# A change to a kernel

A Trainium2 kernel in raw Bass. Each change is traced through the code before it is run; then its result is given, and at the end why.

## The inputs

From the reference program:

~~~python
D_MODEL = 1024
BATCH = 1
SEQ = 512
DEPTH = 2
A_HEADS = 4
A_HEAD_DIM = 64
A_WIDTH = A_HEADS * 2 * A_HEAD_DIM
Q_BLOCK = 128
B_WIDTH = 512
B_GROUPS = 4
B_GROUP_DIM = B_WIDTH // B_GROUPS
B_CHUNK = 128
C_HEADS = 8
C_HEAD_DIM = 64
C_WIDTH = C_HEADS * C_HEAD_DIM
C_PATTERNS = ((128, 1), (512, 4), (2048, 16))
C_BLOCK = 128
N_BRANCH = 3
BRANCH_WIDTH = 512
IN_COLS = 4 * A_WIDTH + 3 * B_WIDTH + 4 * C_WIDTH + N_BRANCH * D_MODEL
ROPE_THETA = 500000.0
ROPE_FRAC = 4
EPS = 1e-6
HEAD_DIM = 64
GROUP_HEADS = 4
GROUP_WIDTH = GROUP_HEADS * HEAD_DIM
N_GROUPS = 4
MIX_WIDTH = N_GROUPS * GROUP_WIDTH
BLOCK = 128
NEG_INF = -1e30
FOX_H = GROUP_HEADS
FOX_BIAS_INIT = 3.0
MLA_H = GROUP_HEADS
MLA_Q_RANK = D_MODEL // 4
MLA_KV_RANK = D_MODEL // 8
MLA_NOPE = HEAD_DIM
MLA_ROPE = HEAD_DIM // 2
MLA_V = HEAD_DIM
ROPE_THETA_2 = 10000.0
SB_H = GROUP_HEADS
SWA_H = GROUP_HEADS
SWA_KV_H = 2
WINDOW = 128
D_FF = ((8 * D_MODEL + 767) // 768) * 256
ALPHA = (2.0 * DEPTH) ** 0.25
def setup_inputs(seed=0):
    out = dict(first_inputs(seed))
    for name, value in second_inputs(seed + 1).items():
        if name != "x":
            out[name + "_2"] = value
    return out
def setup_inputs(seed=0):
    import zlib
    import numpy as np
    out = dict(_drawn_inputs(seed))
    spreads = {}
    factors = {'lam_k1': 2.705,
     'lam_q2': 2.928,
     'subln_g': 3.949,
     'sgu_ln_g': 7.19,
     'sgu_ln_b': 8.0,
     'fox_b_f_2': 64.0,
     'mla_g_q_2': 8.0,
     'mla_g_kv_2': 7.242,
     'swa_sinks_2': 7.216,
     'mix_g_2': 5.257}
    for name, (base, spread) in spreads.items():
        noise = np.random.default_rng([zlib.crc32(name.encode()), seed]).standard_normal(out[name].shape)
        drawn = base * np.exp(spread * noise) if base else spread * noise
        out[name] = __import__('jax').numpy.asarray(drawn.astype(out[name].dtype))
    for name, factor in factors.items():
        out[name] = (out[name] * factor).astype(out[name].dtype)
    return out
~~~

## The kernel

This version passes the check below. Parts that the changes do not touch are left out, as marked.

~~~python
import math
from contextlib import ExitStack
import concourse.bass as bass
from concourse import mybir
F32 = mybir.dt.float32
F32R = mybir.dt.float32r
I32 = mybir.dt.int32
ALU = mybir.AluOpType
ACT = mybir.ActivationFunctionType
AX = mybir.AxisListType
DEPTH = 2
SEQ = 512
D = 1024
P = 128
NB = SEQ // P
KD = D // P
# ... lines 17 to 23 left out
HD = 64
# ... lines 25 to 32 left out
N_A = 4
# ... lines 34 to 62 left out
P1_NORM, P1_SUBLN, P1_LAM, P1_INIT, P1_KEEP = 0, 8, 9, 9 + 4 * HD, 10 + 4 * HD
# ... lines 64 to 67 left out
COLS = max(P1_COLS, P2_COLS)
# ... lines 69 to 76 left out
    def wait(self, value=None):
        self.eng.wait_ge(self.sem, self.n if value is None else value)
TOTAL1 = {"unit_done": B1_UNITS, "tile_out0": 20 + 3 * KD, "tile_out1": 20 + 3 * KD, "tok_ready": 3 * (NB - 1), "tok_out": 2 * NB,
          "r_ready": 16, "r_out": 16, "rot_loaded0": 64 * N_ATT, "rot_loaded1": 64 * N_ATT, "qk_ready": 2 * N_ATT, "qk_placed": 96 * N_ATT,
          "scores_ready": 64, "max_ready": 64, "probs_ready": 64, "probs_normed": 32, "t_ready": 48, "t_out": 48,
          "pv_done": 32, "o_out": N_ATT, "sq_ready": N_A, "rs_ready": N_A, "z_ready": 4 + N_ATT, "v_ready": NB,
          "vb_ready": 2 * NB, "y_ready": 12, "merged": KD, "stat_ready": 1, "lam_exp": 2,
          "sq_parts": N_A}
# ... lines 85 to 91 stand in the diff
          "seven_split": 7 * PAIRS * SEVEN_PARTS, "last_cast": LAST_UNITS, "last_split": LAST_UNITS}
class Counts:
    def __init__(self, names, stage):
        self.names, self.ones, self.twos = names, min(stage, DEPTH), max(stage - DEPTH, 0)
    def __call__(self, sem, value):
        name = self.names.get(sem.num, "")
        return self.ones * TOTAL1.get(name, 0) + self.twos * TOTAL2.get(name, 0) + value
def program(nc, x_in, pos_in, const_in, mask_in, swa_in, rope2_in, col_in, w_in, row1_in,
            row2_in, out):
    ctx = ExitStack()
    with ctx:
        base = nc.sbuf_base
        top = [(base + 31) // 32 * 32]
        addr = {}
        def sb(name, shape, dt=F32, at=None):
            size = 4
            for s in shape[1:]:
                size *= s
            offset = top[0] if at is None else at
            addr[name] = offset
            if at is None:
                top[0] += (size + 31) // 32 * 32
            return nc.alloc_sbuf_tensor_at(name, shape, dt, offset=offset)
        names = {}
        def sem(name):
            made = ctx.enter_context(nc.semaphore(name))
# ... lines 118 to 128 left out
        mult = sb("mult", [P, SEQ])
# ... lines 130 to 143 left out
        sz = [sb(f"sz{i}", [P, SEQ]) for i in range(2)]
        z_t = sb("z_t", [P, SEQ])
        nrm = sb("nrm", [P, SEQ])
        rope_a = sb("rope_a", [P, SEQ])
        rope_b = sb("rope_b", [P, SEQ])
        ytmp = sb("ytmp", [P, SEQ])
# ... lines 150 to 153 left out
        colp = sb("colp", [P, COLS])
# ... lines 155 to 158 left out
        gain_diag = [sb("gain_diag0", [P, KD, P], at=addr["act_hi"]), sb("gain_diag1", [P, KD, P], at=addr["sz0"])]
        hn1 = [sb(f"hn1_{tb}", [P, D], at=addr["act_hi"] + 4 * D * tb) for tb in range(NB)]
        ln_row = sb("ln_row", [P, 2 * D], at=addr["pn0"])
        high = 10 * 4 * SEQ
# ... lines 163 to 173 left out
        cq_t = [sb(f"cq_t{i}", [P, SEQ], at=addr[name]) for i, name in enumerate(("mult", "vs0"))]
# ... lines 175 to 191 left out
        ps = [ctx.enter_context(nc.psum_tensor(f"bank{i}", [P, SEQ], F32)) for i in range(8)]
        PT, S, T, R, O = ps[0:2], ps[2:4], ps[4:6], ps[6], ps[7]
# ... lines 194 to 197 left out
        q_two = [[act_hi[:, 10 + m, :] for m in range(2)], [sb("q_two", [P, SEQ], F32R, at=addr["qs1"]), ext_r[0]]]
        k_two = [[act_lo[:, 10 + m, :] for m in range(2)], ext_r[1:3]]
        k_lo = [[sb(f"k_lo{2 * i + m}", [P, SEQ], F32R, at=at) for m, at in enumerate(pair)]
                for i, pair in enumerate(((addr["ks0"], addr["ks1"]), (addr["rope_b"], addr["const"] + 4 * C_SEL)))]
        q_lo = sb("q_lo", [P, SEQ], F32R, at=addr["qs0"])
# ... lines 203 to 208 stand in the diff
        sp_low = [sb(f"sp_low{i}", [P, SEQ], F32R, at=addr[name]) for i, name in enumerate(("rope_a", "ext3", "pn0", "pn1"))]
        sp_high = [act_hi[:, 4 + i, :] for i in range(4)]
        sum_high, sum_low = [act_lo[:, 4 + m, :] for m in range(2)], [act_lo[:, 6 + m, :] for m in range(2)]
        ident = const[:, C_IDENT:C_IDENT + P]
# ... lines 213 to 220 left out
        x_loaded = [sem(f"x_loaded{tb}") for tb in range(NB)]
# ... lines 222 to 244 left out
        gain_diag_ready = sem("gain_diag_ready")
# ... lines 246 to 257 left out
        r_ready = sem("r_ready")
# ... lines 259 to 261 left out
        qk_ready = sem("qk_ready")
# ... lines 263 to 265 left out
        probs_ready = sem("probs_ready")
        probs_normed = sem("probs_normed")
        t_ready = sem("t_ready")
        t_out = sem("t_out")
        pv_done = sem("pv_done")
        o_out = sem("o_out")
        sq_ready = sem("sq_ready")
        rs_ready = sem("rs_ready")
# ... lines 274 to 276 left out
        y_ready = sem("y_ready")
# ... lines 278 to 282 left out
        sb_scores = sem("sb_scores")
        sb_masked = sem("sb_masked")
# ... lines 285 to 290 left out
        sq_parts = sem("sq_parts")
# ... lines 292 to 307 left out
        dve_step = sem("dve_step")
        act_step = sem("act_step")
        final_ready = sem("final_ready")
# ... lines 311 to 381 left out
        def entry_transpose(pe, e, tb, src, halves=(0, 1)):
# ... lines 383 to 395 left out
        def entry_hi(act, e, tb, halves=(0, 1)):
# ... lines 397 to 399 left out
        def entry_lo(dve, e, tb, halves=(0, 1)):
# ... lines 401 to 409 left out
        def rms_scale(dve, e, tb, cols=slice(0, D), ready=norm_in):
# ... lines 411 to 425 left out
        def ln_scale(dve, i, tb, cols=slice(0, D)):
            dve.wait_ge(ln_ready, NB * i + tb + 1)
            return nc.vector.scalar_tensor_tensor(out=x[:, tb, cols], in0=hn[tb][:, cols], scalar=small[:, 20 + tb:21 + tb],
                                                  in1=ln_row[:, D:2 * D][:, cols], op0=ALU.mult, op1=ALU.add)
# ... lines 430 to 441 left out
        def tile_part(pe, n, b, before, ks, kt=KD, mov=None, at=0, done=unit_done):
# ... lines 443 to 454 left out
        def tile_columns(pe, e, n, b, before, part):
            cols = slice(2 * P * part, 2 * P * part + 2 * P)
# ... lines 457 to 474 left out
        def tok_block(n, j, tb, kts, st_hi, st_lo, banks=TOK):
            wh = hi_of(n).rearrange("p (k c) -> p k c", c=SEQ)
            wl = lo_of(n).rearrange("p (k c) -> p k c", c=SEQ)
            cols = slice(tb * P, (tb + 1) * P)
# ... lines 479 to 482 left out
        def tok_unit(pe, n0, j, units, kts, st_hi, st_lo, before, banks=TOK):
# ... lines 484 to 495 left out
        def tok_group_by_block(pe, n0, units, kts, st_hi, st_lo, before, operand, after, banks=TOK):
# ... lines 497 to 501 left out
        def tok_rest_by_block(pe, n0, units, kts, st_hi, st_lo, after, banks=TOK):
# ... lines 503 to 525 left out
        LAST = N_ATT - 1
# ... lines 527 to 538 left out
            return (tile, f) if f <= LAST else None
# ... lines 540 to 548 stand in the diff
        def banks1(a, qb):
            return PT if (a, qb) == (LAST, NB - 1) else S
        JOINED1 = range(N_A, LAST)
        GROUPS1 = []
        for a in range(N_ATT):
# ... lines 554 to 559 stand in the diff
            return (a, 1) if qb == 0 and a in JOINED1 else (a, qb)
        def columns1(a, qb):
            return slice(P, 3 * P) if second1(a, qb) else slice(0, (qb + 1) * P)
# ... lines 563 to 608 left out
        LATE = {0: "wv", 2: "cq", 4: "ckv", 7: "uv0", 10: "uv1", 11: "e1", 14: "sv0", 18: "sv1", 19: "e3",
# ... lines 610 to 613 left out
        rot2 = {"kr": rope_b, "qr": nrm}
        STACK = 3 * 32
        qr_two, kr_two = [act_hi[:, 4 + j, :] for j in range(4)], act_lo[:, 4, :]
        qr_hi, qr_lo = act_lo[:, 5, :], act_lo[:, 6, :]
# ... lines 618 to 624 stand in the diff
        vw_t = ext[3][:, :].rearrange("p (b c) -> p b c", c=P)
        DEST = {"wq0": wq_t[0], "wq1": wq_t[1], "wk": wk_t, "ckv": ckv_t, "cq0": cq_t[0], "cq1": cq_t[1],
# ... lines 627 to 682 left out
        def step_before(a, qb, steps=1):
# ... lines 684 to 687 left out
        def sync_program(sp):
# ... lines 689 to 711 left out
                sp.dma_start(raw_of(n), w_in[stored_at(n), :, :]).then_inc(last_loaded[i], 16)
# ... lines 713 to 719 stand in the diff
            load(3)
            sp.dma_start(colp[:, P1_SUBLN:COLS], col_in[0, :, P1_SUBLN:COLS]).then_inc(cols_loaded, 16)
# ... lines 722 to 845 left out
        def split_to(dve, n):
            for u in range(split_units[0], min(n, UNITS - 1) + 1):
# ... lines 848 to 850 left out
                elif u in TURN:
                    dve.wait_ge(hi_cast, TURN[u] + 1)
                    nc.vector.tensor_tensor(lo_of(u), raw_of(u), hi_of(u).bitcast(F32), ALU.subtract) \
# ... lines 854 to 862 stand in the diff
                act.wait_ge(gain_summed, 2 * layer + c + 1)
                nc.scalar.activation(gain_row[:, SEQ * c:SEQ * (c + 1)], T[c][:, :], ACT.Copy).then_inc(gain_ready, 1)
        def gain_diagonal(dve, layer):
            if layer:
# ... lines 867 to 875 stand in the diff
                if j % 2 == 0:
# ... lines 877 to 880 left out
                    last.then_inc(unit_done, 1)
# ... lines 882 to 894 stand in the diff
                for tb in range(1, NB):
# ... lines 896 to 946 left out
            def sum_squares(a):
                pe.wait_ge(sq_ready, at(sq_ready, a + 1))
                pe.wait_ge(r_out, at(r_out, R1["sum", a]))
                nc.tensor.matmul(R[:, :], ones_r[:, :], act_hi[:, 9, :], start=True, stop=False)
                nc.tensor.matmul(R[:, :], ones_r[:, :], sq_lo[:, :], start=False, stop=True).then_inc(r_ready, 1)
            def scores(a, qb):
                u, nk = 8 * a + 2 * qb, (qb + 1) * P
                i, bank, block_q = a % 2, banks1(a, qb), slice(qb * P, (qb + 1) * P)
# ... lines 955 to 978 left out
            def pv(a, qb):
# ... lines 980 to 983 left out
                cols = slice(qb * P, (qb + 1) * P)
# ... lines 985 to 1027 left out
            def late(a, qb):
# ... lines 1029 to 1084 left out
                    entry_transpose(pe, e + 1, tb - 1, hn_of(e + 1, tb - 1)[:, :] if layer + 1 < DEPTH else x[:, tb - 1, :])
# ... lines 1086 to 1091 stand in the diff
                nc.scalar.activation(small[:, 6:8], small[:, 4:6], ACT.Exp).then_inc(lam_exp, 1)
            def first_rms(tb):
                act.wait_ge(x_loaded[tb], 16)
# ... lines 1095 to 1306 left out
        def vector_block1(dve, st, layer):
            at, n0, e = Counts(names, layer), layer * B1_UNITS, ENTRY1[layer]
            def residual(tb, c=1):
                if layer:
                    tok_wait(dve, at(tok_ready, (NB - 1) * (c - 2)), tb, n0)
                    cols = slice(c * SEQ, (c + 1) * SEQ)
                    nc.vector.tensor_tensor(x[:, tb, cols], x[:, tb, cols], TOK[tb][:, :], ALU.add).then_inc(tok_out, 1)
# ... lines 1314 to 1415 left out
            def rotate(tile, f):
# ... lines 1417 to 1429 left out
                if which:
# ... lines 1431 to 1436 left out
                    last.then_inc(qk_ready, 1)
                else:
                    nc.vector.tensor_tensor(q_lo[:, :], rope_a[:, :], two[0][:, :].bitcast(F32), ALU.subtract) \
                      .then_inc(qk_ready, 1)
# ... lines 1441 to 1447 stand in the diff
            def silu_z(f):
                dve.wait_ge(z_ready, at(z_ready, 4 + f + 1))
                b = head_unit("z", f) % 2
                nc.vector.scalar_tensor_tensor(out=sz[f % 2][:, :], in0=z_t[:, :], scalar=1.0, in1=PT[b][:, :],
                                               op0=ALU.add, op1=ALU.mult).then_inc(tile_out[b], 1)
            def normalise(a, qb):
# ... lines 1454 to 1459 stand in the diff
                if a < N_A:
                    st.wait(st(nc.vector.tensor_scalar(small[:, 41:42], small[:, 41:42], small[:, 8:9], None, ALU.mult)))
                    st.wait(st(nc.vector.tensor_scalar(prob[1][:, own], prob[1][:, own], small[:, 41:42], None, ALU.mult)))
                    nc.vector.scalar_tensor_tensor(out=pn[0][:, own], in0=prob[0][:, own], scalar=small[:, 40:41],
                                                   in1=prob[1][:, own], op0=ALU.mult, op1=ALU.subtract) \
                      .then_inc(probs_normed, 1)
                else:
                    st.wait(st(nc.vector.tensor_scalar(pn[0][:, own], prob[0][:, own], small[:, 40:41], None, ALU.mult)))
                    nc.vector.tensor_scalar(pn[1][:, own], prob[1][:, own], small[:, 41:42], None, ALU.mult) \
                      .then_inc(probs_normed, 1)
            def split_squares(a):
                dve.wait_ge(sq_parts, at(sq_parts, a + 1))
                st.wait(st(nc.vector.tensor_copy(act_hi[:, 9, :], nrm[:, :])))
                nc.vector.tensor_tensor(sq_lo[:, :], nrm[:, :], act_hi[:, 9, :].bitcast(F32), ALU.subtract).then_inc(sq_ready, 1)
            def epilogue(a, finish=True):
                z = head_unit("z", a)
                dve.wait_ge(tile_out[z % 2], at(tile_out[z % 2], before1(z) + 1))
                if a < N_A:
                    dve.wait_ge(rs_ready, at(rs_ready, a + 1))
                    st.wait(st(nc.vector.tensor_tensor(rope_a[:, :], ext[0][:, :], nrm[:, :], ALU.mult)))
                    st.wait(st(nc.vector.scalar_tensor_tensor(out=ytmp[:, :], in0=rope_a[:, :], scalar=small[:, 9:10],
                                                              in1=sz[a % 2][:, :], op0=ALU.mult, op1=ALU.mult)))
                else:
                    dve.wait_ge(pv_done, at(pv_done, 4 * a + 4))
                    nc.vector.scalar_tensor_tensor(out=ytmp[:, :], in0=O[:, :], scalar=0.5, in1=sz[a % 2][:, :],
                                                   op0=ALU.mult, op1=ALU.mult).then_inc(o_out, 1)
                    dve.wait_ge(o_out, at(o_out, a + 1))
                if finish:
                    split_y(a if a < N_A else 8 + a - N_A)
            rotate("q", 0)
            split_to(dve, n0 + B1_HEADS + 3)
            rotate("k", 0)
# ... lines 1492 to 1499 stand in the diff
                    if (a, qb) == (0, 0):
# ... lines 1501 to 1517 stand in the diff
            total, term = ytmp[:, :], rope_a[:, :]
            for mm in range(KD):
                if mm == 0 and layer + 1 < DEPTH:
                    gain_diagonal(dve, layer + 1)
                for i in range(3):
# ... lines 1523 to 1528 left out
                    if i:
                        st.wait(st(nc.vector.tensor_tensor(total, total, term, ALU.add)))
# ... lines 1531 to 1542 left out
        def tensor_block2(pe, layer):
# ... lines 1544 to 1558 left out
            def v_transpose(name):
                tile_wait(name)
                r_free(name)
# ... lines 1562 to 1577 stand in the diff
                if KIND[a] == FOX:
                    pe.wait_ge(gate_ready, at(gate_ready, 1))
                elif KIND[a] == MLA:
                    pe.wait_ge(qk_ready, at(qk_ready, 2))
# ... lines 1582 to 1603 left out
            def scores(a, qb):
# ... lines 1605 to 1609 left out
                S = [bank[:, columns(a, qb)] for bank in banks(a, qb)]
# ... lines 1611 to 1681 left out
            def sb_pv(a, j):
# ... lines 1683 to 1690 left out
                last.then_inc(pv_done, 1)
            def step_scores(step):
                (sb_scores_of if is_sb(step) else scores)(*divmod(step, NB))
            def between(step):
                if is_sb(step):
                    sb_between(*divmod(step, NB))
                else:
                    probs_transpose(*divmod(step, NB), 0)
                    probs_transpose(*divmod(step, NB), 1)
            def weighted_v(step):
                (sb_pv if is_sb(step) else pv)(*divmod(step, NB))
            def fill(step, half):
# ... lines 1703 to 1714 stand in the diff
                return tok_block(n0 + B2_WO + j, j, tb, KD, act_hi, act_lo, WO_BANKS[0])
# ... lines 1716 to 1765 left out
            pe.wait_ge(y_ready, at(y_ready, 6))
            split_wait(pe, n0 + B2_WO + 2)
# ... lines 1768 to 1774 stand in the diff
            for tb in range(NB):
                if tb == NB - 1:
                    pe.wait_ge(r_out, at(r_out, R2["e7"] + 1))
                last = tok_block(n0 + B2_WO + 3, 0, tb, KD, act_hi, act_lo, WO_BANKS[1])
            last.then_inc(unit_done, 1)
            pe.wait_ge(y_ready, at(y_ready, 8))
# ... lines 1781 to 1799 left out
            def seven_products(h):
                for q, (a, bank) in enumerate(SEVEN):
                    for p in range(PAIRS):
# ... lines 1803 to 1805 left out
                        high, low = hi_slot(at(seven_split, k)), seven_source(q, p, down_lo, sum_lo)
# ... lines 1807 to 1843 left out
        def scalar_block2(act, st, layer):
# ... lines 1845 to 1931 left out
            def sb_weights(a, j):
                lo, w = (NB - 1 - j) * P, w_of(a, j)
                for m in range(2):
                    act.wait_ge(sb_cum, at(sb_cum, w + m + 1))
                    act.wait_ge(pv_done, at(pv_done, NB * a + j - 1))
                    nc.scalar.activation(sb_weights_at(j)[m][:, lo:SEQ], banks(a, j)[m][:, lo:SEQ], ACT.Exp) \
                      .then_inc(sb_prob, 1)
            def latent_squares(names, squares):
                for name, square in zip(names, squares):
                    t = TILE[name]
# ... lines 1942 to 1948 stand in the diff
                act.wait_ge(gate_in, at(gate_in, 1))
                y, el = sz[0][0:4, :], sz[1][0:4, :]
# ... lines 1951 to 1962 left out
            for step in range(STEPS):
# ... lines 1964 to 1966 left out
                late = LATE.get(step - 1, "")
# ... lines 1968 to 2058 left out
        def ln_entry(dve, st, e, i, n, residual):
            split_to(dve, n)
            dve.wait_ge(ln_rows_loaded, 16 * (i + 1))
            for tb in range(NB):
                residual(tb)
                gained = ln_gain(st, i, tb)
# ... lines 2065 to 2079 left out
        def residual_sum(dve, before, n_end, c, scale, tb, sums, banks=TOK):
            cols = slice(c * SEQ, (c + 1) * SEQ)
            tok_wait(dve, before, tb, n_end)
            acc = dict(accum_out=small[:, 2 * tb + c:2 * tb + c + 1]) if sums else {}
            nc.vector.scalar_tensor_tensor(out=x[:, tb, cols], in0=x[:, tb, cols], scalar=scale,
                                           in1=banks[tb][:, :], op0=ALU.mult, op1=ALU.add, **acc).then_inc(tok_out, 1)
        def centre(dve, done, tb):
            dve.wait_ge(tok_out, done)
            nc.vector.tensor_scalar(small[:, 52 + tb:53 + tb], small[:, 2 * tb:2 * tb + 1],
# ... lines 2089 to 2098 stand in the diff
        def vector_block2(dve, st, layer):
            at, n0, e, ff = Counts(names, DEPTH + layer), first_unit(DEPTH + layer), ENTRY2[layer], ENTRY_FF[layer]
            def last_out(tb):
                tok_wait(dve, at(tok_ready, -(NB - 1)), tb, n0)
                nc.vector.tensor_tensor(x[:, tb, SEQ:D], x[:, tb, SEQ:D], TOK[tb][:, :], ALU.add).then_inc(tok_out, 1)
# ... lines 2104 to 2121 left out
            def row_max(a, qb, m):
                u, c = u_of(a, qb, m), 2 * qb + m
                nm = small[:, 24 + c:25 + c]
                nk = (qb + 1) * P - first_key(a, qb)
                dve.wait_ge(scores_ready, at(scores_ready, u_of(*last_of(a, qb), m) + 1))
                if u >= 2:
                    dve.wait_ge(probs_normed, at(probs_normed, u // 2 - (KIND[a] == FOX and not is_sb(NB * a + qb - 1))))
                if (a, qb) == (SB0 + 2, 0):
                    dve.wait_ge(sb_low, at(sb_low, TOTAL2["sb_low"]))
                elif (a, qb) == (SB0 + 2, 1):
                    dve.wait_ge(sb_cum, at(sb_cum, TOTAL2["sb_cum"]))
                mask = swa[:, head_of(a, m), 2 * P - nk:2 * P] if KIND[a] == SWA else causal[:, SEQ - nk:SEQ]
                own = columns(a, qb)
                top_ = masked_max(banks(a, qb)[m][:, own], mask, probs_at(a, qb)[m][:, own], nm)
                if KIND[a] != SWA:
                    top_.then_inc(max_ready, 1)
                    return
                st.wait(st(top_))
                h = head_of(a, m)
                nc.vector.tensor_tensor(nm, nm, small[:, 48 + h:49 + h], ALU.min).then_inc(max_ready, 1)
            def normalise(a, qb):
                u, own = u_of(a, qb, 0), columns(a, qb)
                l, r = small[:, 32 + 2 * qb:34 + 2 * qb], small[:, 40:42]
                dve.wait_ge(probs_ready, at(probs_ready, u + 2))
                if NB * a + qb > TAIL:
                    dve.wait_ge(probs_normed, at(probs_normed, u // 2))
                if KIND[a] == SWA:
                    st.wait(st(nc.vector.tensor_tensor(l, l, small[:, 44:46], ALU.add)))
                st.wait(st(nc.vector.reciprocal(r, l)))
                if u and not second(a, qb):
                    dve.wait_ge(t_ready, at(t_ready, u))
                if (a, qb) == (SB0 + 2, 0):
                    dve.wait_ge(sb_cum, at(sb_cum, TOTAL2["sb_cum"]))
                st.wait(st(nc.vector.tensor_scalar(pn[0][:, own], probs_at(a, qb)[0][:, own], small[:, 40:41], None, ALU.mult)))
                nc.vector.tensor_scalar(pn[1][:, own], probs_at(a, qb)[1][:, own], small[:, 41:42], None, ALU.mult) \
                  .then_inc(probs_normed, 1)
# ... lines 2158 to 2163 left out
            def split_key():
                high, low = slice(32, 64), slice(64, 96)
# ... lines 2166 to 2200 left out
            def sb_mask(a, j):
                own, w = slice((NB - 1 - j) * P, (NB - j) * P), w_of(a, j)
                for m in range(2):
                    dve.wait_ge(sb_scores, at(sb_scores, w + m + 1))
                    bank = banks(a, j)[m][:, own]
# ... lines 2206 to 2228 left out
            def sb_split_sum(a, j):
# ... lines 2230 to 2234 left out
                for m in range(2):
                    st.wait(sum_step[m])
                    nc.vector.tensor_tensor(sum_low[m][:, lo:SEQ], sz[m][:, lo:SEQ], sum_high[m][:, lo:SEQ].bitcast(F32),
                                            ALU.subtract).then_inc(sb_sum, 1)
            def sb_add_and_low(a, j):
                lo = (NB - 1 - j) * P
                for m in range(2):
                    source = softplus_at(j)[m][:, lo:SEQ]
                    if j < NB - 1:
                        dve.wait_ge(sb_sum, at(sb_sum, sums_of(a, j - 1) + m + 1))
                        sum_step[m] = st(nc.vector.tensor_tensor(sz[m][:, lo:SEQ], sz[m][:, lo:SEQ], source, ALU.add))
                        st.wait(sum_step[m])
                    st.wait(high_step[m])
                    i = 2 * (j % 2) + m
# ... lines 2249 to 2257 stand in the diff
                st.wait(st(nc.vector.tensor_copy(sq_hi[:, :], nrm[:, :])))
                nc.vector.tensor_tensor(sq_lo[:, :], nrm[:, :], sq_hi[:, :].bitcast(F32), ALU.subtract).then_inc(sq_ready, 1)
# ... lines 2260 to 2264 left out
            for step in range(STEPS):
                a, qb = divmod(step, NB)
                late, made = LATE.get(step, ""), LATE.get(step - 1, "")
# ... lines 2268 to 2278 left out
                        next_split(name)
# ... lines 2280 to 2285 stand in the diff
                    rotate("qr", 1, qr_t)
                for name in (*ENDS.get((step - 1, 0), []), *ended):
# ... lines 2288 to 2313 left out
                if not is_sb(step) and made != "cq":
# ... lines 2315 to 2357 left out
            def even_tile(h, p, units, j):
                product(units, SEVEN_TILES * h, j, ytmp[:, :])
                difference = minus(y_raw[:, p, 1, :], first_rows, second_rows)
                high = st(nc.vector.tensor_copy(y_hi[:, p, 0, :], first_rows))
# ... lines 2362 to 2433 left out
        with nc.Block() as block:
# ... lines 2435 to 2444 left out
            def _(act):
# ... lines 2446 to 2454 left out
                act.wait_ge(final_ready, NB + 1)
                act.dma_start(out[(NB - 1) * P:NB * P, SEQ:D], x[:, NB - 1, SEQ:D]).then_inc(stored, 16)
            @block.vector
            def _(dve):
# ... lines 2459 to 2463 left out
                split_to(dve, UNITS - 1)
# ... lines 2465 to 2476 stand in the diff
def _t_unit(np, w):
# ... lines 2478 to 2490 left out
def _block1_units(np, w_in, w_branch, w_out):
    cols = lambda c, n=P: w_in[:, c:c + n]
# ... lines 2493 to 2507 left out
def _block2_units(np, w_in, w_uq, w_ukv, w_o, w_gate, w_up, w_down):
    cols = lambda c, n=P: w_in[:, c:c + n]
# ... lines 2510 to 2547 left out
    for at, width, half in ((C_ROPE1, HD, HD // 8), (C_ROPE2, 32, 16)):
# ... lines 2549 to 2621 left out
~~~

## The check

Each version is built for the chip and then run in the instruction-level simulator with its race detector on. The run must end, and the outputs must be finite and agree with the reference within bounds. A version can fail by a data race, a semaphore race, a deadlock, NaN or inf, wrong values, a read of memory that it has not written, or a refusal by the build. The simulator fills memory that was never written with NaN and refuses most reads of bytes that still belong to an earlier tile.

## Change 1, to the kernel above

~~~diff
--- before.py
+++ after.py
@@ -85,7 +85,7 @@
 TOTAL2 = {"unit_done": B2_UNITS, "tile_out0": MIX_TILES[0] + 22, "tile_out1": MIX_TILES[1] + 22,
           "tok_ready": 4 * (NB - 1), "tok_out": 4 * NB, "small_done": 5, "r_ready": 13, "r_out": 13, "rot_loaded0": 96, "rot_loaded1": 128, "gate_in": 1, "key_placed": 16, "stack_placed0": 112, "stack_placed1": 96, "rope_split": 2, "qk_ready": 2,
           "scores_ready": 48, "max_ready": 48, "probs_ready": 48, "probs_normed": 24, "t_ready": 48, "t_out": 48,
-          "pv_done": 32, "o_out": 8, "sq_ready": 6, "sq_parts": 5, "rs_ready": 6, "y_ready": 8, "sb_scores": 16, "sb_masked": 16,
+          "pv_done": 32, "o_out": 8, "sq_ready": 6, "sq_parts": 6, "rs_ready": 6, "y_ready": 8, "sb_scores": 16, "sb_masked": 16,
           "sb_ln": 16, "sb_soft": 16, "sb_low": 12, "sb_cum": 16, "sb_sum": 12, "sb_prob": 16, "gate_ln": 1, "gate_ready": 1,
           "latent_ready": 3, "gu_ready": END_TILES, "pair_ready": 2 * PAIRS * SEVEN_PARTS, "down_done": 14 * SEVEN_PARTS,
           "down_added": 14 * SEVEN_PARTS, "sums_made": 4 * PAIRS * SEVEN_PARTS, "seven_cast": 7 * PAIRS * SEVEN_PARTS,
@@ -203,6 +203,8 @@
         sq_tmp = rope_b
         sq_hi = sb("sq_hi", [P, SEQ], F32R, at=addr["rope_b"])
         sq_lo = sb("sq_lo", [P, SEQ], F32R, at=addr["nrm"])
+        latent_sq = {"cq": (sq_lo, sb("cq_sq_lo", [P, SEQ], F32R, at=addr["sz0"])),
+                     "ckv": (sq_lo, sb("ckv_sq_lo", [P, SEQ], F32R, at=addr["z_t"]))}
         ones_r = sb("ones_r", [P, P], F32R, at=addr["const"] + 4 * C_ONES)
         tri_r = sb("tri_r", [P, 2 * P], F32R, at=addr["const"] + 4 * C_NTRI)
         neg_tri_r, neg_ones_r = tri_r[:, 0:P], tri_r[:, P:2 * P]
@@ -540,9 +542,9 @@
         LATE1 = {}
         for a in range(N_ATT):
             if a < LAST:
-                LATE1[a, 2] = ("v", a + 1)
+                LATE1[a, 2 if a == N_A else 3] = ("v", a + 1)
             if 1 <= a <= N_A:
-                LATE1[a, 3] = ("sum", a - 1)
+                LATE1[a, 3 if a == N_A else 2] = ("sum", a - 1)
         ROTATE1 = {(a, qb): (tile, a + 1) for a in range(LAST) for qb, tile in enumerate("qk")}
         R1 = {use: i for i, use in enumerate([("mix", g) for g in range(4)] + [("v", 0)]
                                              + [LATE1[key] for key in sorted(LATE1)])}
@@ -554,6 +556,7 @@
             GROUPS1 += [((a, 0), (a, 1))] if a in JOINED1 else [((a, 0),), ((a, 1),)]
             GROUPS1 += [((a, 2),), ((a, 3),)]
         GROUP1_AT = {group[0]: i for i, group in enumerate(GROUPS1)}
+        EPILOGUE1 = {(a + 2, 1 if a == N_A - 1 else 0): a for a in range(N_A)}
         def second1(a, qb):
             return qb == 1 and a in JOINED1
         def last1(a, qb):
@@ -618,7 +621,7 @@
         def stacked(a, qb):
             return KIND[a] == MLA and (a % 2 == 1 or qb == NB - 1)
         SQUARES = {"cq": 1, "ckv": 2, "e1": 3, "e3": 4, "e5": 5, "e7": 6}
-        TWO_SQUARES = {"cq": 1, "e1": 2, "e3": 3, "e5": 4, "e7": 5}
+        TWO_SQUARES = {"cq": 1, "ckv": 2, "e1": 3, "e3": 4, "e5": 5, "e7": 6}
         V_TILES = ("wv", "uv0", "uv1", "sv0", "sv1", "fv0", "fv1")
         assert len(R1) == TOTAL1["r_out"] and len(R2) == TOTAL2["r_out"]
         assert sum(signal is small_done for signal, _ in DONE.values()) == TOTAL2["small_done"]
@@ -713,7 +716,8 @@
             sp.dma_start(const[:, 0:2 * P], const_in[:, 0:2 * P]).then_inc(ident_loaded, 16)
             sp.dma_start(colp[:, 0:P1_SUBLN], col_in[0, :, 0:P1_SUBLN]).then_inc(norm_loaded, 16)
             for tb in range(NB):
-                sp.dma_start(x[:, tb, :], x_in[tb * P:(tb + 1) * P, :]).then_inc(x_loaded[tb], 16)
+                if tb:
+                    sp.dma_start(x[:, tb, :], x_in[tb * P:(tb + 1) * P, :]).then_inc(x_loaded[tb], 16)
                 if tb < 2:
                     load(tb)
             load(2)
@@ -854,9 +858,9 @@
                       .then_inc(split_done, 1)
                 split_units[0] = u + 1
         def gain_sums(pe, layer):
-            pe.wait_ge(gain_diag_ready, layer + 1)
             diag = gain_diag[layer][:, :, :].rearrange("p k c -> p (k c)")
             for c in range(2):
+                pe.wait_ge(gain_diag_ready, 2 * layer + c + 1)
                 nc.tensor.matmul(T[c][:, :], ones_r[:, :].bitcast(F32) if layer else ones, diag[:, SEQ * c:SEQ * (c + 1)], start=True, stop=True).then_inc(gain_summed, 1)
         def gain_copies(act, layer):
             for c in range(2):
@@ -867,9 +871,10 @@
                 dve.wait_ge(cols_loaded, 16 * (layer + 1))
             else:
                 dve.wait_ge(norm_loaded, 16)
-            nc.vector.tensor_tensor(gain_diag[layer][:, :, :], ident.unsqueeze(1).to_broadcast([P, KD, P]),
-                                    colp[:, P1_NORM:P1_NORM + KD].unsqueeze(2).to_broadcast([P, KD, P]), ALU.mult) \
-              .then_inc(gain_diag_ready, 1)
+            for c in range(2):
+                nc.vector.tensor_tensor(gain_diag[layer][:, 4 * c:4 * c + 4, :], ident.unsqueeze(1).to_broadcast([P, 4, P]),
+                                        colp[:, P1_NORM + 4 * c:P1_NORM + 4 * c + 4].unsqueeze(2).to_broadcast([P, 4, P]),
+                                        ALU.mult).then_inc(gain_diag_ready, 1)
         def tensor_block1(pe, layer):
             at, n0, e = Counts(names, layer), layer * B1_UNITS, ENTRY1[layer]
             def v_block(j, tb):
@@ -882,13 +887,15 @@
                 elif j == NB - 1:
                     last.then_inc(tok_ready, 1)
             if layer == 0:
-                def zero_products(n):
+                def zero_products(n, cols=SEQ):
                     for _ in range(n):
-                        nc.tensor.matmul(O[:, :], ytmp[:, 0:P], ytmp[:, :], start=True, stop=True)
+                        nc.tensor.matmul(O[:, 0:cols], ytmp[:, 0:P], ytmp[:, 0:cols], start=True, stop=True)
                 pe.wait_ge(zeros_ready, 1)
-                zero_products(2)
+                zero_products(1)
+                zero_products(1, SEQ // 2)
                 pe.wait_ge(ident_loaded, 16)
                 gain_sums(pe, 0)
+                zero_products(1)
                 entry_transpose(pe, e, 0, hn[0], (0,))
                 zero_products(2)
                 v_block(0, 0)
@@ -1086,6 +1093,8 @@
             tok_group_by_block(pe, n0 + B1_OUT + 4, 4, KD, mrg_hi, mrg_lo, at(tok_out, NB), (merged, at(merged, 0)), after)
         def scalar_block1(act, st, layer):
             at, n0, e = Counts(names, layer), layer * B1_UNITS, ENTRY1[layer]
+            if layer == 0:
+                act.dma_start(x[:, 0, :], x_in[0:P, :]).then_inc(x_loaded[0], 16)
             nc.scalar.preload_act_table_set("natural_log_exp_and_others")
             def lam_exps():
                 act.wait_ge(lam_exp, at(lam_exp, 1))
@@ -1441,7 +1450,7 @@
             def row_max(a, qb, m):
                 u, nk, own = 8 * a + 2 * qb + m, (qb + 1) * P, columns1(a, qb)
                 dve.wait_ge(scores_ready, at(scores_ready, 8 * a + 2 * last1(a, qb)[1] + m + 1))
-                if u >= 2:
+                if u >= 2 and not second1(a, qb):
                     dve.wait_ge(probs_normed, at(probs_normed, 4 * a + qb))
                 masked_max(banks1(a, qb)[m][:, own], (causal if a < N_A else mult)[:, SEQ - nk:SEQ], prob[m][:, own],
                            small[:, 24 + 2 * qb + m:25 + 2 * qb + m]).then_inc(max_ready, 1)
@@ -1454,6 +1463,8 @@
                 own = columns1(a, qb)
                 l, r = small[:, 32 + 2 * qb:34 + 2 * qb], small[:, 40:42]
                 dve.wait_ge(probs_ready, at(probs_ready, 8 * a + 2 * qb + 2))
+                if second1(a, qb):
+                    dve.wait_ge(probs_normed, at(probs_normed, 4 * a + qb))
                 st.wait(st(nc.vector.reciprocal(r, l)))
                 if (a or qb) and not second1(a, qb):
                     dve.wait_ge(t_ready, at(t_ready, ti1(a, qb - 1, 1) + 1 if qb else ti1(a - 1, 3, 1) + 1))
@@ -1492,8 +1503,10 @@
             split_to(dve, n0 + B1_HEADS + 5)
             for a in range(N_ATT):
                 for qb in range(NB):
-                    row_max(a, qb, 0)
-                    row_max(a, qb, 1)
+                    if not second1(a, qb):
+                        for own in GROUPS1[GROUP1_AT[a, qb]]:
+                            row_max(*own, 0)
+                            row_max(*own, 1)
                     before = steps_back(a, qb, 1)
                     if before and fill_of(*before) == ("z", before[0]):
                         silu_z(before[0])
@@ -1501,17 +1514,22 @@
                         split_to(dve, n0 + B1_HEADS + 6)
                     elif fill_of(*before):
                         split_to(dve, n0 + head_unit(*fill_of(*before)) + 3)
+                    if second1(a, qb):
+                        normalise(a, qb)
                     if before in ROTATE1:
                         rotate(*ROTATE1[before])
-                    if qb == (2 if a in JOINED1 else 1) and a > N_A:
+                    if (a, qb) in EPILOGUE1:
+                        if qb:
+                            dve.wait_ge(qk_ready, at(qk_ready, 2 * a + 3))
+                        epilogue(EPILOGUE1[a, qb])
+                    elif qb == (2 if a in JOINED1 else 1) and a > N_A:
                         epilogue(a - 1, False)
                     elif qb == 3 and a > N_A:
                         split_y(8 + a - 1 - N_A)
                         dve.wait_ge(y_ready, at(y_ready, 4 + a))
-                    normalise(a, qb)
-                    if qb == 0 and 2 <= a < N_A + 2:
-                        epilogue(a - 2)
-                    if qb == 2 and 1 <= a <= N_A:
+                    if not second1(a, qb):
+                        normalise(a, qb)
+                    if qb == (2 if a in JOINED1 else 1) and 1 <= a <= N_A:
                         split_squares(a - 1)
             epilogue(LAST)
             split_to(dve, n0 + B1_GATE + 4)
@@ -1562,16 +1580,13 @@
                 for b in range(NB):
                     last = nc.tensor.transpose(R[:, b * P:(b + 1) * P], DEST[name][:, b * P:(b + 1) * P], ident)
                 last.then_inc(r_ready, 1)
-            def sum_squares(name, squares):
+            def sum_squares(name):
                 pe.wait_ge(sq_ready, at(sq_ready, SQUARES[name]))
                 r_free(name)
                 bank = S[1] if name == "e7" else R
-                if name[0] == "e":
-                    nc.tensor.matmul(bank[:, :], ones_r[:, :], sq_hi[:, :], start=True, stop=False)
-                    last = nc.tensor.matmul(bank[:, :], ones_r[:, :], sq_lo[:, :], start=False, stop=True)
-                else:
-                    last = nc.tensor.matmul(bank[:, :], ones_r[:, :].bitcast(F32), squares[:, :], start=True, stop=True)
-                last.then_inc(r_ready, 1)
+                high, low = latent_sq.get(name, (sq_hi, sq_lo))
+                nc.tensor.matmul(bank[:, :], ones_r[:, :], high[:, :], start=True, stop=False)
+                nc.tensor.matmul(bank[:, :], ones_r[:, :], low[:, :], start=False, stop=True).then_inc(r_ready, 1)
             def operands_wait(a):
                 tile_wait(q_name(a))
                 tile_wait(k_name(a))
@@ -1703,12 +1718,8 @@
                 for name in dict.fromkeys(name for name, k in PARTS[step, half]):
                     part(name, [k for other, k in PARTS[step, half] if other == name])
             def late_work(name):
-                if name == "cq":
-                    sum_squares(name, sz[0])
-                elif name == "ckv":
-                    sum_squares(name, z_t)
-                elif name[0] == "e":
-                    sum_squares(name, nrm)
+                if name[0] in "ce":
+                    sum_squares(name)
                 else:
                     v_transpose(name)
             def out_block(j, tb):
@@ -1768,7 +1779,7 @@
             for tb in range(NB):
                 last = out_block(2, tb)
                 if tb == 1:
-                    sum_squares("e7", nrm)
+                    sum_squares("e7")
             last.then_inc(unit_done, 1)
             pe.wait_ge(o_out, at(o_out, N_ATT))
             split_wait(pe, n0 + B2_WO + 3)
@@ -1942,7 +1953,7 @@
                     act.wait_ge(tile_out[t % 2], at(tile_out[t % 2], t // 2 + 1))
                     last = nc.scalar.activation(square[:, :], DEST[name][:, :], ACT.Square)
                     if name == names[-1]:
-                        last.then_inc(sq_ready if len(names) == 1 else sq_parts, 1)
+                        last.then_inc(sq_parts, 1)
                     else:
                         st.wait(st(last))
             def gate_log():
@@ -2089,10 +2100,12 @@
                                     small[:, 2 * tb + 1:2 * tb + 2], -1.0 / D, ALU.add, ALU.mult).then_inc(ln_centre, 1)
         def last_down(dve, layer):
             at, n_end = Counts(names, DEPTH + layer), first_unit(DEPTH + layer + 1)
-            def one(tb):
+            def one(tb, between=None):
                 for c in range(2):
                     residual_sum(dve, at(tok_ready, 2 * (NB - 1) + tb + c), n_end - LAST_UNITS // 2 * (1 - c), c, 1.0, tb, True,
                                  LAST_BANKS[c])
+                    if between and c == 0:
+                        between(tb - 1)
                 centre(dve, at(tok_out, 2 * NB + 2 * tb + 2), tb)
                 dve.wait_ge(ln_centre, NB * LN2[layer] + tb + 1)
             return one
@@ -2249,9 +2262,14 @@
                     nc.vector.tensor_tensor(sp_low[i][:, lo:SEQ], source, sp_high[i][:, lo:SEQ].bitcast(F32), ALU.subtract) \
                       .then_inc(sb_low, 1)
             high_step, sum_step = [0, 0], [0, 0]
+            def split_latent(name, squares):
+                high, low = latent_sq[name]
+                st.wait(st(nc.vector.tensor_copy(high[:, :], squares[:, :])))
+                nc.vector.tensor_tensor(low[:, :], squares[:, :], high[:, :].bitcast(F32), ALU.subtract).then_inc(sq_ready, 1)
             def add_squares(name, a, b):
                 dve.wait_ge(sq_parts, at(sq_parts, TWO_SQUARES[name]))
-                nc.vector.tensor_tensor(a[:, :], a[:, :], b[:, :], ALU.add).then_inc(sq_ready, 1)
+                st.wait(st(nc.vector.tensor_tensor(a[:, :], a[:, :], b[:, :], ALU.add)))
+                split_latent(name, a)
             def add_and_split(name):
                 dve.wait_ge(sq_parts, at(sq_parts, TWO_SQUARES[name]))
                 st.wait(st(nc.vector.tensor_tensor(nrm[:, :], nrm[:, :], sq_tmp[:, :], ALU.add)))
@@ -2280,6 +2298,9 @@
                 if not is_sb(step) and step <= TAIL:
                     row_max(a, qb, 0)
                     row_max(a, qb, 1)
+                if late == "ckv":
+                    dve.wait_ge(sq_parts, at(sq_parts, TWO_SQUARES["ckv"]))
+                    split_latent("ckv", z_t)
                 if LATE.get(step - 2) == "cq":
                     query_latents(1)
                 if ROTATE2.get(step - 1) == "qr":
@@ -2465,12 +2486,12 @@
                 i, residual = LN2[-1], last_down(dve, DEPTH - 1)
                 dve.wait_ge(ln_rows_loaded, 16 * (i + 1))
                 gained = {}
+                def finish(tb):
+                    st.wait(gained[tb])
+                    ln_scale(dve, i, tb).then_inc(final_ready, 1)
                 for tb in range(NB):
-                    residual(tb)
+                    residual(tb, finish if tb else None)
                     gained[tb] = ln_gain(st, i, tb)
-                    if tb:
-                        st.wait(gained[tb - 1])
-                        ln_scale(dve, i, tb - 1).then_inc(final_ready, 1)
                 st.wait(gained[NB - 1])
                 for c in range(2):
                     ln_scale(dve, i, NB - 1, slice(c * SEQ, (c + 1) * SEQ)).then_inc(final_ready, 1)
~~~

### Trace

1. Hunks in order.
 - `TOTAL2["sq_parts"]` goes from 5 to 6.
 - `latent_sq`: new F32R views at `sz0` and `z_t`; high part in `sq_lo` (bytes of `nrm`).
 - `LATE1`: swaps step 2 and step 3 of the "v" and "sum" late work, except at a = N_A.
 - `EPILOGUE1`: new table. `TWO_SQUARES`: "ckv" inserted as 2.
 - `sync_program` and `scalar_block1`: the load of `x[:, 0, :]` moves from the SP queue to the ACT queue.
 - `gain_sums` and `gain_diagonal`: two halves, `gain_diag_ready` twice per layer. `zero_products`: different widths and places, bank O.
 - Block 1 `row_max`, `normalise` and main loop: joined maxima first, second `normalise` moved, epilogues and `split_squares` moved.
 - Block 2: `sum_squares` uses two F32R products; ACT squares always bump `sq_parts`; `split_latent` on DVE.
 - `last_down` and the tail: `ln_scale(tb - 1)` goes between the two residual halves.

2. `sq_parts` and `sq_ready` totals. ACT now ends every group with `last.then_inc(sq_parts, 1)`. Groups cq, ckv, e1, e3, e5, e7 give 6. DVE waits are 1, 2, 3, 4, 5, 6 by `TWO_SQUARES`. `sq_ready` still gets one each: `split_latent` for cq and ckv, `add_and_split` for four e's, total 6, matching `SQUARES`. The counts close.

3. `split_latent`, element level. cq: `add_squares` waits its own add by `st.wait`, then copies to `nrm` as F32R, waits, then writes `low` over `sz0` while reading `sz0`: the same element is read and written, in a single pass with identical patterns. Each view is written under its F32R name before PE reads it behind `sq_ready`. Both matmul operands are F32R, as in the e branch, and one group with `start=True` then `stop=True` sits in R. PE reads no squares buffer that DVE has not finished.

4. Does the new write of `nrm` hit a live value? cq writes `nrm` around step 2 and ckv at step 4 (`if late == "ckv"`), just before `query_latents(1)`, which also falls at step 4 because `LATE.get(2)` is "cq". If the cq scale lived in `nrm`, that second half would read clobbered values. The destination of that scale, and the body of `query_latents`, are in left-out lines. Likewise `rot2` places "qr" in `nrm`; its fill is left out. The printed lines show no collision, and this remains the main uncertainty.

5. Is cq's high part still being read by PE when ckv overwrites it? The wait would come through `rs_ready` in the first query-latent half, whose call is left out. No printed line shows the write unordered.

6. x load. `x_loaded[0]` gets one +16 from the ACT queue, the SP loop skips tb = 0, and `first_rms` waits 16. The Trainium skill's DMA page gives ACT as an HWDGE issuer, and all queues share the same 16 engines. Nothing was ordered by the SP position, since each block has its own semaphore. Closed.

7. Gain halves. Layer 0 reaches 1, 2 and layer 1 reaches 3, 4; the waits are `2 * layer + c + 1`, which is 1, 2, 3, 4. Half c covers k = 4c to 4c+3, 512 columns, exactly `diag[:, SEQ * c:SEQ * (c + 1)]`. Closed.

8. Zero products write O[:, 0:256] and O whole with `start=True`, on PE only, between other PE work; `ytmp` was already read by later zero products. The Trainium skill's TensorE page says matmuls complete in program order. Closed.

9. `LATE1`. The R total of 16 means 4 + 1 + 7 + 4, so N_ATT = 8 and LAST = 7. Steps become (0,3) v1; (1,2) sum0, (1,3) v2; (2,2) sum1; (3,2) sum2; (4,2) v5, (4,3) sum3; (5,3) v6; (6,3) v7. Each key is unique, so 11 entries remain and `R1` sorts consistently. v of a+1 still precedes head a+1.

10. Joined maxima. For a = 5, at qb = 0 four maxima run: u = 40 to 43. `scores_ready` was already awaited up to the second member by `last1`, so no new wait for later scores. The first waits `probs_normed` 20, which covers `prob` columns P:3P from (4,3). `max_ready` order is unchanged. Dropping the wait on second is needed, as `normalise(5,0)` now follows. That wait moves to `normalise(5,1)`: `probs_normed` 21 before `reciprocal` rewrites `small[:, 40:42]`. `GROUP1_AT` has a key for every non-second step. Closed.

11. Epilogues: (2,0)→0, (3,0)→1, (4,0)→2, (5,1)→3. At (2,0) epilogue 0 waits `rs_ready` 1, from sum0 at (1,2), with `sq_ready` 1 from `split_squares(0)` at (1,1). Maxima for the current step are already issued, so ACT can run its exponentials; no cycle appears. At (5,1) sum3 at (4,3) feeds `rs_ready` 4.

12. `rope_a` at (5,1): `rotate("q", 6)` ends with `q_lo` reading `rope_a`, and the epilogue overwrites it. The wait is `qk_ready` 2·5+3 = 13; heads 0 to 5 give 12, and q of 6 is the 13th, issued before. The wait holds and is satisfiable, provided `steps_back(5, 1, 1)` is (5,0).

13. `sz[1]` at epilogue 3: `silu_z(5)` would overwrite it. `fill_of` gives fills 0 and 1 to k and v, so z of 5 fills at step 2 or 3 and `silu_z(5)` comes after (5,1). `ytmp`: epilogue 4 at (5,2) follows `rotate("k", 6)`. The `y_ready` wait of 9 at (5,3) still has heads 0 to 4 plus four mixes.

14. `act_hi[:, 9, :]`: `split_squares(a - 1)` at (a,1) rewrites what PE read for sum a−2; the epilogue at (a,0) waited `rs_ready`, downstream of those products. For a = 4 it is at (4,2), after (4,0). Could ACT's square sit after its exponentials of (a,2), whose maxima now follow `split_squares`? ACT lines are left out; no printed cycle.

15. Tail. For tb = 1, `finish(0)` runs after residual half 0: it waits `gained[0]` and `ln_ready`, whose cause, `ln_centre`, was raised in the prior trip. `final_ready` sums to 3 + 2 = NB + 1, in the same order. Closed.

16. Weighing: every printed count and ordering closes. The riskiest access is the `nrm` write for ckv at step 4, with the DVE wait on early squares next; PE's read of it is closed by `sq_ready`, while the fate of other `nrm` users is unseen. The forecast is a pass, with a data race or wrong values through `nrm` as the alternative.

Verdict before the run: it passes the check (chance of passing: 69 in 100).

### Result

The version passed the check. It also gave the right result on a Trainium2 chip.

## Why change 1 passed

A near version failed with a data race:

~~~text
RaceCondition: Single-core race (core 0)
WRITE(small_103) without proper synchronization with prior op READ(small_103) which is DVE instruction #346, but this WRITE is only synchronized with DVE instructions through #345.
Prior Instruction I-18499 : DVE TensorScalarPtr wait:S[dve_step]>=158 out=[dt.float32@pn1_88_set:[[512, 128], [1, 128]]] in=[dt.float32@prob1_86_set:[[512, 128], [1, 128]], dt.float32@small_103_set+41:[[64, 128], [1, 1]]] op0=AluOpType.mult reverse0=False op1=AluOpType.bypass reverse1=False apply_transpose=False is_tensor_scalar_addr=False is_scalar_tensor_tensor=False is_tensor_tensor_scan=False negate_second_output=False  update:S[probs_normed]++1
[cut]
~~~

From that version to this one (the hunks that bear on the fault; 17 others are left out):

~~~diff
--- before.py
+++ after.py
@@ -1456,4 +1464,6 @@
                 l, r = small[:, 32 + 2 * qb:34 + 2 * qb], small[:, 40:42]
                 dve.wait_ge(probs_ready, at(probs_ready, 8 * a + 2 * qb + 2))
+                if second1(a, qb):
+                    dve.wait_ge(probs_normed, at(probs_normed, 4 * a + qb))
                 st.wait(st(nc.vector.reciprocal(r, l)))
                 if (a or qb) and not second1(a, qb):
~~~

The riskiest place is the scratch pair `small[:, 40:42]` on the joined heads 4 to 6. `normalise(a, 0)` ends with a multiply into `pn[1]` that reads `small[:, 41:42]`; its own increment is on `probs_normed`. `normalise(a, 1)` then lets `reciprocal(r, l)` overwrite the pair.

Before the change, `row_max(a, 1, m)` waited on `probs_normed` for 4a + 1 on the same DVE queue, so that read was done. The change must drop that wait, because both maxima now come before `normalise(a, 0)`, which gives that count. It puts it back in `normalise`: `if second1(a, qb):` followed by `dve.wait_ge(probs_normed, at(probs_normed, 4 * a + qb))`.

The near version lacks those two lines. Its message names I-18499, which reads `small_103_set+41`, writes 128 columns of `pn1` and increments `probs_normed`; the write is synchronised only through #345, one instruction short. The writer is not named; the second `reciprocal` is the likely one.

The rule comes from the message: the checker wants a wait even between two DVE instructions. The vector-engine page measures a stale read after a write on this engine, not an overwrite after a read, so harm on a chip is not shown here.

The trace in hindsight. Step 10 decided it: it drops the wait for second members, follows it to `normalise(5,1)`, and names "`probs_normed` 21 before `reciprocal` rewrites `small[:, 40:42]`". Recounted, 4·5 + 1 = 21, and the near version fails where that wait is missing. Step 16 ranked the `nrm` write as riskier; no printed message bears on it.

Step 9's list skips v3 and v4, yet its total of 11 entries is right.

Steps 4, 5, 13 and 14 rested on left-out lines, and step 12 on `steps_back`. The pass settles their doubts for the simulator: no collision on `nrm`, and no cycle through the moved `split_squares`. The chip run gave right values.

To carry over. When a reordering removes a wait from one Vector helper, list every scratch operand that wait also protected, such as the shared `small[:, 40:42]`, and find the line that now waits before its next write, even on the same engine.
